# A change to a kernel

A Trainium2 kernel in raw Bass for eight cores. Each change is traced through the code before it is run; then its result is given, and at the end why.

## The inputs

From the reference program:

~~~python
D_MODEL = 1024
BATCH = 4
SEQ = 8192
DEPTH = 1
D_FF = 2816
D_CONV = D_MODEL // 2
D_POOL = D_MODEL - D_CONV
CONV_WIDTH = 31
POOL_WINDOWS = (2, 4, 8, 16)
N_POOL_GROUPS = len(POOL_WINDOWS)
POOL_GROUP = D_POOL // N_POOL_GROUPS
D_IN = 2 * D_CONV + D_POOL
RMS_EPS = 1e-6
LN_EPS = 1e-5
FFN_RES_WEIGHT = 0.5
def setup_inputs(seed: int = 0) -> dict:
    key = jax.random.key(seed)
    ks = jax.random.split(key, 24)
    f32 = jnp.float32
    def nrm(k, shape, fan_in):
        return jax.random.normal(k, shape, f32) * (fan_in ** -0.5)
    def gain(k, n):
        return 1.0 + 0.02 * jax.random.normal(k, (n,), f32)
    def bias(k, n):
        return 0.02 * jax.random.normal(k, (n,), f32)
    return {
        "x": jax.random.normal(ks[0], (BATCH, SEQ, D_MODEL), f32),
        "ffn1_norm": gain(ks[1], D_MODEL),
        "ffn1_w_gate": nrm(ks[2], (D_MODEL, D_FF), D_MODEL),
        "ffn1_w_up": nrm(ks[3], (D_MODEL, D_FF), D_MODEL),
        "ffn1_w_down": nrm(ks[4], (D_FF, D_MODEL), D_FF),
        "mix_norm": gain(ks[5], D_MODEL),
        "w_in": nrm(ks[6], (D_MODEL, D_IN), D_MODEL),
        "conv_dw": nrm(ks[7], (CONV_WIDTH, D_CONV), CONV_WIDTH),
        "conv_dw_b": bias(ks[8], D_CONV),
        "conv_ln_g": gain(ks[9], D_CONV),
        "conv_ln_b": bias(ks[10], D_CONV),
        "conv_pw": nrm(ks[11], (D_CONV, D_CONV), D_CONV),
        "pool_w": nrm(ks[12], (N_POOL_GROUPS, POOL_GROUP, POOL_GROUP), POOL_GROUP),
        "pool_scale": gain(ks[13], D_POOL),
        "w_out": nrm(ks[14], (D_CONV + D_POOL, D_MODEL), D_CONV + D_POOL),
        "ffn2_norm": gain(ks[15], D_MODEL),
        "ffn2_w_gate": nrm(ks[16], (D_MODEL, D_FF), D_MODEL),
        "ffn2_w_up": nrm(ks[17], (D_MODEL, D_FF), D_MODEL),
        "ffn2_w_down": nrm(ks[18], (D_FF, D_MODEL), D_FF),
        "final_norm": gain(ks[19], D_MODEL),
    }
~~~

## The kernel

This version passes the check below. Parts that the changes do not touch are left out, as marked.

~~~python
import numpy as np
import concourse.bass as bass
import concourse.mybir as mybir
from concourse.bass_utils import run_bass_kernel_spmd
F32 = mybir.dt.float32
BF16 = mybir.dt.bfloat16
AF = mybir.ActivationFunctionType
ALU = mybir.AluOpType
D_MODEL = 1024
D_FF = 2816
D_CONV = 512
CONV_W = 31
KC = 8
FCH = 11
CC = 4
HALO = 32
SUBW = 512
TT = 1024
NSLOT = 6
NBANK = 8
NBF = 4
NTMP = 3
NDG = 3
RMS_EPS = 1e-6
LN_EPS = 1e-5
V_FFN1, V_MIX, V_FFN2, V_FIN = 0, 8, 16, 24
V_NORM = (V_FFN1, V_MIX, V_FFN2, V_FIN)
V_CB, V_LNG, V_LNB, V_PSC = 32, 36, 40, 44
V_DW = 48
NV = V_DW + CC * CONV_W
A, B, H = 0, 1, 2
SUB_N = (SUBW, SUBW, HALO)
SUB_SL = (slice(HALO, HALO + SUBW), slice(HALO + SUBW, HALO + TT), slice(0, HALO))
GROUPS = ((0, 4), (4, 4), (8, 3))
class Once:
    def __init__(self, eng):
        self.eng, self.got = eng, {}
    def wait_ge(self, s, v):
        if self.got.get(s.name, 0) < v:
            self.got[s.name] = v
            self.eng.wait_ge(s, v)
def schedule(nt):
    out = []
    pending = []
    def flush():
        out.extend(pending)
        pending.clear()
    def ffn(j, f, subs):
        for s in subs:
            for fc in range(8):
                out.append(("up", j, f, s, fc))
                if s != H and fc == 5:
                    flush()
        for s in subs:
            for fc in range(8, 11):
                out.append(("up", j, f, s, fc))
        for dg in range(2):
            for s in subs:
                for dl in range(4):
                    out.append(("down", j, f, s, 0, dg * 4 + dl))
        for g0, nf in GROUPS:
            for s in subs:
                for fi in range(nf):
                    out.append(("up", j, f, s, FCH + g0 + fi))
        for s in subs:
            for dg in range(2):
                for dl in range(4):
                    out.append(("down", j, f, s, 1, dg * 4 + dl))
                if dg == 0 and s != H:
                    flush()
            if f == 0:
                pending.append(("norm", j, 1, s))
            else:
                out.append(("norm", j, 3, s))
                out.append(("out", j, s))
                if j + 1 < nt:
                    out.append(("load", j + 1, s))
                    pending.append(("norm", j + 1, 0, s))
    for j in range(nt):
        subs = (H, A, B) if j == 0 else (A, B)
        if j == 0:
            for s in subs:
                out.append(("load", 0, s))
            for s in subs:
                out.append(("norm", 0, 0, s))
        ffn(j, 0, subs)
        for s in subs:
            for c in range(CC):
                out.append(("ag", j, s, c))
                if s == A and c == 1:
                    flush()
            for c in range(CC):
                out.append(("p", j, s, c))
            if s == A:
                out.append(("hist", j, A))
        for c in range(CC):
            out.append(("conv", j, A, c))
# ... lines 98 to 109 left out
        for dc in range(KC):
# ... lines 111 to 113 left out
            out.append(("pw", j, B, c))
        for g in range(CC):
            out.append(("pool", j, B, g))
        out.append(("norm", j, 2, A))
        for dc in range(KC):
            out.append(("wo", j, B, dc))
        pending.append(("norm", j, 2, B))
        ffn(j, 1, (A, B))
    flush()
    return out
def bank_table(steps):
    tab = {}
    turns = [0] * NBANK
    held = set()
    at = 0
    def give(lab, hold=False):
        nonlocal at
        while at in held:
            at = (at + 1) % NBANK
        tab[lab] = (at, turns[at])
        turns[at] += 1
        if hold:
            held.add(at)
        at = (at + 1) % NBANK
    for st in steps:
        kind = st[0]
        if kind == "up":
            give(("gate",) + st[1:])
            give(("upm",) + st[1:])
        elif kind == "ag":
            give(("a",) + st[1:])
            give(("g",) + st[1:])
        elif kind == "conv":
            give(st, hold=True)
        elif kind == "evac":
            give(("s1",) + st[1:], hold=True)
            give(("s2",) + st[1:], hold=True)
            for c in range(CC):
                held.discard(tab[("conv",) + st[1:] + (c,)][0])
        elif kind == "ln":
            held.discard(tab[("s1",) + st[1:]][0])
            held.discard(tab[("s2",) + st[1:]][0])
        elif kind in ("norm", "down", "p", "pw", "pool", "wo"):
            give(st)
    return tab
def weight_order(nt):
    out = []
    for j in range(nt):
        for f in (0, 1):
            nm = ("ffn1", "ffn2")[f]
            for half in range(2):
                for g, (g0, nf) in enumerate(GROUPS):
                    fc = half * FCH + g0
                    end = fc + nf - 1
                    out.append((("g", j, f, half, g), nm + "_g", 0, 8, fc * 128, nf * 128, ("gate", j, f, B, end)))
                    out.append((("u", j, f, half, g), nm + "_u", 0, 8, fc * 128, nf * 128, ("upm", j, f, B, end)))
                for dg in range(2):
                    for q, (k0, nk) in enumerate(((0, 8), (8, 3))):
                        out.append((("d", j, f, half, dg, q), nm + "_d", (half * FCH + k0) * 128, nk, dg * 512, 512,
                                    ("down", j, f, B, half, dg * 4 + 3)))
            if f == 0:
                out.append((("wa", j), "w_in", 0, 8, 0, 512, ("a", j, B, 3)))
                out.append((("wg", j), "w_in", 0, 8, 512, 512, ("g", j, B, 3)))
                out.append((("wp", j), "w_in", 0, 8, 1024, 512, ("p", j, B, 3)))
                out.append((("pw", j), "conv_pw", 0, 4, 0, 512, ("pw", j, B, 3)))
                out.append((("pl", j), "pool_w", 0, 4, 0, 128, ("pool", j, B, 3)))
                out.append((("wo", j, 0), "w_out", 0, 8, 0, 512, ("wo", j, B, 3)))
                out.append((("wo", j, 1), "w_out", 0, 8, 512, 512, ("wo", j, B, 7)))
    return out
def build_program(nt=4):
    TOK = nt * TT
    nc = bass.Bass("TRN2", target_bir_lowering=False)
    def din(name, shape):
        return nc.dram_tensor(name, list(shape), F32, kind="ExternalInput").ap()
    xT_d = din("xT", [D_MODEL, HALO + TOK])
    pos_d = din("pos", [128, 16])
    vecs_d = din("vecs", [128, NV])
    ident_d = din("ident", [128, 128])
    W = {}
# ... lines 193 to 197 left out
    W["conv_pw"] = din("conv_pw", [D_CONV, D_CONV])
    W["pool_w"] = din("pool_w", [4 * 128, 128])
    W["w_out"] = din("w_out", [D_MODEL, D_MODEL])
    outT_d = nc.dram_tensor("outT", [D_MODEL, TOK], F32, kind="ExternalOutput").ap()
    WCOLS = HALO + TT
    sb = nc.alloc_sbuf_tensor
    xT = sb("xT_sb", [128, KC, WCOLS], F32)
    hT = sb("hT_sb", [128, KC, WCOLS], BF16)
    actT = sb("actT_sb", [128, FCH, WCOLS], BF16)
    wring = [sb(f"wr{i}", [128, 8, 512], BF16) for i in range(NSLOT)]
    bfr = [sb(f"bfr{i}", [128, SUBW], BF16) for i in range(NBF)]
    tmpf = [sb(f"tmpf{i}", [128, SUBW], F32) for i in range(NTMP)]
    stt = [sb(f"stt{i}", [128, SUBW], F32) for i in range(2)]
    lnM = sb("lnM", [128, SUBW], F32)
    lnV = sb("lnV", [128, SUBW], F32)
    ubuf = [sb(f"ubuf{i}", [128, CC, HALO + SUBW], BF16) for i in range(2)]
    pbuf = [sb(f"pbuf{i}", [128, CC, 16 + SUBW], F32) for i in range(2)]
    psc = [sb(f"psc{i}", [128, 16 + SUBW], F32) for i in range(2)]
    convo = sb("convo", [128, CC, SUBW], F32)
    yb = sb("yb", [128, CC, SUBW], BF16)
    mixed = [sb(f"mixed{i}", [128, SUBW], BF16) for i in range(2)]
    catT = sb("catT", [128, 2 * CC, SUBW], BF16)
    dgr = [sb(f"dgr{i}", [128, 8, 128], BF16) for i in range(NDG)]
    dgp = [sb(f"dgp{i}", [128, 8, 128], BF16) for i in range(NDG)]
    vecs = sb("vecs_sb", [128, NV], F32)
    wh = sb("wh_sb", [128, CC * CONV_W], F32)
    ones = sb("ones_sb", [128, 128], BF16)
    ident = sb("ident_sb", [128, 128], BF16)
    identf = sb("identf_sb", [128, 128], F32)
# ... lines 227 to 229 left out
    fix = sb("fix_sb", [128, 16], F32)
    bank = [nc.alloc_psum_tensor(f"bank{i}", [128, SUBW], F32) for i in range(NBANK)]
    sem = nc.alloc_semaphore
    bank_full = [sem(f"bank_full{i}") for i in range(NBANK)]
    bank_free = [sem(f"bank_free{i}") for i in range(NBANK)]
    w_full = [sem(f"w_full{i}") for i in range(NSLOT)]
    x_in = [[sem(f"x_in{s}_{c}") for c in range(KC)] for s in range(3)]
    x_out = [[sem(f"x_out{s}_{c}") for c in range(KC)] for s in range(2)]
    c_vecs, c_pos, c_ident = sem("c_vecs"), sem("c_pos"), sem("c_ident")
    const_ready = sem("const_ready")
    sq_done = sem("sq_done")
    sq_used = sem("sq_used")
    rstd_done = sem("rstd_done")
    h_done = sem("h_done")
# ... lines 244 to 256 left out
    BANK = bank_table(steps)
    worder = weight_order(nt)
    WN = {w[0]: n for n, w in enumerate(worder)}
    norms = [st for st in steps if st[0] == "norm"]
    NORM = {st: i for i, st in enumerate(norms)}
    SQ = {}
# ... lines 263 to 267 left out
    SQ_USED = {}
# ... lines 269 to 280 left out
    TMP = {}
# ... lines 282 to 288 left out
    HN = {st: i for i, st in enumerate(st for st in norms if st[2] < 3)}
    FIN = {(st[1], st[3]): i for i, st in enumerate(st for st in norms if st[2] == 3)}
    LN = {(st[1], st[2]): i for i, st in enumerate(st for st in steps if st[0] == "ln")}
    HIST = {(st[1], st[2]): i for i, st in enumerate(st for st in steps if st[0] == "hist")}
    def full_of(lab):
        b, u = BANK[lab]
        return bank_full[b], u + 1
    def free_of(lab):
        b, u = BANK[lab]
        return bank_free[b], u + 1
    def tmp_free(k):
        lab = tmp_labels[k - NTMP]
        if lab[0] == "up":
            return free_of(("upm",) + lab[1:])
        if lab[0] == "ag":
            return free_of(("a",) + lab[1:])
        return y_done, LN[(lab[1], lab[2])] * CC + lab[3] + 1
    def h_label(j, n, s):
        return ("norm", j, n, s)
    def x_done(j, n, s, c):
        if n == 0:
            return x_in[s][c], 16 * (j + 1)
        if n == 1:
            return free_of(("down", j, 0, s, 1, c))
        if n == 2:
            return free_of(("wo", j, s, c))
        return free_of(("down", j, 1, s, 1, c))
    def pe_program(t):
        need = Once(t)
        def open_bank(lab):
            b, u = BANK[lab]
            if u:
                need.wait_ge(bank_free[b], u)
            return bank[b], bank_full[b]
        def weights(key):
            n = WN[key]
            need.wait_ge(w_full[n % NSLOT], 16 * (n // NSLOT + 1))
            return wring[n % NSLOT]
        need.wait_ge(const_ready, 4)
        dg_n = [0, 0]
        for st in steps:
            kind, j = st[0], st[1]
            if kind == "norm":
                n = SUB_N[st[3]]
                ps, full = open_bank(st)
                for c in range(KC):
                    q = SQ[st + (c,)]
                    need.wait_ge(sq_done, q + 1)
                    ins = t.matmul(ps[:, 0:n], lhsT=ones[:], rhs=bfr[q % NBF][:, 0:n], start=(c == 0), stop=(c == 7))
                    if c < 7:
# ... lines 339 to 341 left out
            elif kind == "up":
                _, _, f, s, fc = st
                n, sl = SUB_N[s], SUB_SL[s]
                half, r = divmod(fc, FCH)
                g, fi = divmod(r, 4)
                for nm, key in (("gate", "g"), ("upm", "u")):
                    w = weights((key, j, f, half, g))
                    ps, full = open_bank((nm,) + st[1:])
                    need.wait_ge(h_done, KC * (HN[h_label(j, 2 * f, s)] + 1))
                    for k in range(KC):
                        ins = t.matmul(ps[:, 0:n], lhsT=w[:, k, fi * 128:(fi + 1) * 128], rhs=hT[:, k, sl],
                                       start=(k == 0), stop=(k == KC - 1))
                    ins.then_inc(full, 1)
            elif kind == "down":
# ... lines 356 to 360 left out
                ps, full = open_bank(st)
                need.wait_ge(*free_of(("upm", j, f, s, half * FCH + FCH - 1)))
                for fl in range(FCH):
                    w = w0 if fl < 8 else w1
# ... lines 365 to 367 left out
            elif kind == "ag":
                _, _, s, c = st
                n, sl = SUB_N[s], SUB_SL[s]
                for nm, key in (("a", "wa"), ("g", "wg")):
                    w = weights((key, j))
                    ps, full = open_bank((nm,) + st[1:])
                    need.wait_ge(h_done, KC * (HN[h_label(j, 1, s)] + 1))
                    for k in range(KC):
                        ins = t.matmul(ps[:, 0:n], lhsT=w[:, k, c * 128:(c + 1) * 128], rhs=hT[:, k, sl],
# ... lines 377 to 412 left out
            elif kind == "evac":
                p1, full1 = open_bank(("s1",) + st[1:])
                p2, full2 = open_bank(("s2",) + st[1:])
                for c in range(2 * CC):
                    q = SQ[st + (c,)]
                    ps, full = (p1, full1) if c % 2 == 0 else (p2, full2)
                    need.wait_ge(sq_done, q + 1)
                    ins = t.matmul(ps[:], lhsT=ones[:], rhs=bfr[q % NBF][:], start=(c < 2), stop=(c >= 6))
                    if c < 6:
# ... lines 422 to 453 left out
    def act_program(a):
        need = Once(a)
        need.wait_ge(const_ready, 4)
        need.wait_ge(c_vecs, 16)
        for st in steps:
            kind, j = st[0], st[1]
            if kind == "norm":
                _, _, nn, s = st
                n, sl, i = SUB_N[s], SUB_SL[s], NORM[st]
                for c in range(KC):
                    q = SQ[st + (c,)]
                    need.wait_ge(*x_done(j, nn, s, c))
                    if q >= NBF:
                        need.wait_ge(*SQ_USED[q - NBF])
                    a.activation(out=bfr[q % NBF][:, 0:n], in_=xT[:, c, sl], func=AF.Square).then_inc(sq_done, 1)
                need.wait_ge(*full_of(st))
                if i >= 2:
                    old = norms[i - 2]
                    if old[2] < 3:
                        need.wait_ge(h_done, KC * (HN[old] + 1))
                    else:
                        need.wait_ge(fin_done, KC * (FIN[(old[1], old[3])] + 1))
                b = BANK[st][0]
                r = stt[i % 2]
                a.activation(out=r[:, 0:n], in_=bank[b][:, 0:n], func=AF.Ln, scale=1.0 / D_MODEL,
                             bias=epsc[:, 0:1]).then_inc(bank_free[b], 1)
                need.wait_ge(*free_of(st))
                a.activation(out=r[:, 0:n], in_=r[:, 0:n], func=AF.Exp, scale=-0.5).then_inc(rstd_done, 1)
            elif kind == "up":
                n, k = SUB_N[st[3]], TMP[st]
                lab = ("gate",) + st[1:]
                b = BANK[lab][0]
                need.wait_ge(*full_of(lab))
                if k >= NTMP:
                    need.wait_ge(*tmp_free(k))
                a.activation(out=tmpf[k % NTMP][:, 0:n], in_=bank[b][:, 0:n], func=AF.Silu).then_inc(bank_free[b], 1)
            elif kind == "ag":
                n, k = SUB_N[st[2]], TMP[st]
                lab = ("g",) + st[1:]
                b = BANK[lab][0]
                need.wait_ge(*full_of(lab))
                need.wait_ge(*tmp_free(k))
                a.activation(out=tmpf[k % NTMP][:, 0:n], in_=bank[b][:, 0:n], func=AF.Tanh,
                             scale=0.5).then_inc(bank_free[b], 1)
            elif kind == "p":
                _, _, s, c = st
                b = BANK[st][0]
                need.wait_ge(*full_of(st))
                if s == H:
                    a.activation(out=pbuf[0][:, c, 0:16], in_=bank[b][:, 16:32],
                                 func=AF.Identity).then_inc(bank_free[b], 1)
                else:
                    if j > 0:
                        need.wait_ge(mixed_done, (2 * (j - 1) + s + 1) * CC)
                        need.wait_ge(hist_done, 2 * (HIST[(j - 1, s)] + 1))
                    a.activation(out=pbuf[s][:, c, 16:16 + SUBW], in_=bank[b][:],
                                 func=AF.Identity).then_inc(bank_free[b], 1)
            elif kind == "evac":
                s = st[2]
                e = LN[(j, s)]
                for c in range(CC):
                    lab = ("conv", j, s, c)
                    b = BANK[lab][0]
                    need.wait_ge(*full_of(lab))
                    if e > 0:
                        need.wait_ge(ln_t, 2 * CC * e)
                    a.activation(out=convo[:, c, :], in_=bank[b][:], func=AF.Identity,
                                 bias=vecs[:, V_CB + c:V_CB + c + 1]).then_inc(bank_free[b], 1)
                    need.wait_ge(*free_of(lab))
                    q = SQ[st + (2 * c,)]
                    need.wait_ge(*SQ_USED[q - NBF])
                    a.activation(out=bfr[q % NBF][:], in_=convo[:, c, :], func=AF.Copy).then_inc(sq_done, 1)
                    need.wait_ge(*SQ_USED[q + 1 - NBF])
                    a.activation(out=bfr[(q + 1) % NBF][:], in_=convo[:, c, :], func=AF.Square).then_inc(sq_done, 1)
            elif kind == "ln":
                s = st[2]
                e = LN[(j, s)]
                need.wait_ge(*free_of(("s2", j, s)))
                a.activation(out=lnV[:], in_=lnV[:], func=AF.Ln, bias=epsc[:, 1:2]).then_inc(lnv_done, 1)
                need.wait_ge(lnv_done, 2 * e + 1)
                a.activation(out=lnV[:], in_=lnV[:], func=AF.Exp, scale=-0.5).then_inc(lnv_done, 1)
                for c in range(CC):
# ... lines 536 to 539 left out
                    a.activation(out=yb[:, c, :], in_=tmpf[k % NTMP][:], func=AF.Silu,
                                 scale=vecs[:, V_LNG + c:V_LNG + c + 1],
                                 bias=vecs[:, V_LNB + c:V_LNB + c + 1]).then_inc(y_done, 1)
            elif kind == "pw":
                _, _, s, co = st
                b = BANK[st][0]
                need.wait_ge(*full_of(st))
                if (j, s) != (0, A):
                    need.wait_ge(*full_of(("wo", j if s == B else j - 1, A if s == B else B, KC - 1)))
                a.activation(out=catT[:, co, :], in_=bank[b][:], func=AF.Copy).then_inc(bank_free[b], 1)
            elif kind == "pool":
                _, _, s, g = st
                b = BANK[st][0]
                need.wait_ge(*full_of(st))
                a.activation(out=catT[:, CC + g, :], in_=bank[b][:], func=AF.Identity,
                             scale=vecs[:, V_PSC + g:V_PSC + g + 1]).then_inc(bank_free[b], 1)
    def dve_program(v):
        need = Once(v)
# ... lines 558 to 563 left out
        for i in range(2):
            v.memset(psc[i][:], 0.0).then_inc(tree, 1)
            n_tree[0] += 1
        need.wait_ge(c_ident, 16)
        v.tensor_copy(out=ident[:], in_=identf[:]).then_inc(const_ready, 1)
        need.wait_ge(c_vecs, 16)
        v.tensor_scalar(out=wh[:], in0=vecs[:, V_DW:V_DW + CC * CONV_W], scalar1=0.5, scalar2=None,
# ... lines 571 to 577 left out
        need.wait_ge(const_ready, 10)
        def diag(c):
            for j0 in range(0, CONV_W, 8):
                nj = min(8, CONV_W - j0)
                k = dg_n[0]
                dg_n[0] += 1
                if k >= NDG:
                    need.wait_ge(*DG_USED[0][k - NDG])
                wsl = wh[:, c * CONV_W + j0:c * CONV_W + j0 + nj]
                v.tensor_tensor(out=dgr[k % NDG][:, 0:nj, :], in0=ident[:].unsqueeze(1).to_broadcast([128, nj, 128]),
                                in1=wsl.unsqueeze(2).to_broadcast([128, nj, 128]),
                                op=ALU.mult).then_inc(dg_done[0], 1)
        for st in steps:
            kind, j = st[0], st[1]
            if kind == "norm" and st[2] < 3:
# ... lines 593 to 595 left out
                if nn == 0 and j > 0:
                    need.wait_ge(*full_of(("upm", j - 1, 1, s, 2 * FCH - 1)))
                elif nn == 1:
                    need.wait_ge(*full_of(("upm", j, 0, s, 2 * FCH - 1)))
                elif nn == 2:
                    need.wait_ge(*full_of(("p", j, s, CC - 1)))
                for c in range(KC):
                    need.wait_ge(*x_done(j, nn, s, c))
                    col = V_NORM[nn] + c
                    v.scalar_tensor_tensor(out=hT[:, c, sl], in0=xT[:, c, sl], scalar=vecs[:, col:col + 1],
                                           in1=stt[i % 2][:, 0:n], op0=ALU.mult, op1=ALU.mult).then_inc(h_done, 1)
            elif kind == "up":
                _, _, f, s, fc = st
                n, sl, k = SUB_N[s], SUB_SL[s], TMP[st]
                half, fl = divmod(fc, FCH)
                lab = ("upm",) + st[1:]
                b = BANK[lab][0]
                need.wait_ge(*full_of(lab))
                need.wait_ge(*free_of(("gate",) + st[1:]))
                if half == 1:
                    need.wait_ge(*full_of(("down", j, f, s, 0, KC - 1)))
                elif f == 1:
                    need.wait_ge(*full_of(("down", j, 0, s, 1, KC - 1)))
                elif j > 0:
                    need.wait_ge(*full_of(("down", j - 1, 1, s, 1, KC - 1)))
                v.tensor_tensor(out=actT[:, fl, sl], in0=bank[b][:, 0:n], in1=tmpf[k % NTMP][:, 0:n],
                                op=ALU.mult).then_inc(bank_free[b], 1)
            elif kind == "down":
                _, _, f, s, half, dc = st
                n, sl = SUB_N[s], SUB_SL[s]
                b = BANK[st][0]
                need.wait_ge(*full_of(st))
                if half == 1:
                    need.wait_ge(*free_of(("down", j, f, s, 0, dc)))
                elif f == 1:
                    need.wait_ge(*free_of(("wo", j, s, dc)))
                v.scalar_tensor_tensor(out=xT[:, dc, sl], in0=bank[b][:, 0:n], scalar=0.5, in1=xT[:, dc, sl],
                                       op0=ALU.mult, op1=ALU.add).then_inc(bank_free[b], 1)
            elif kind == "ag":
                _, _, s, c = st
                n, k = SUB_N[s], TMP[st]
                b = BANK[("a",) + st[1:]][0]
                need.wait_ge(*full_of(("a",) + st[1:]))
                need.wait_ge(*free_of(("g",) + st[1:]))
                ui = 1 if s == B else 0
                c0 = 0 if s == H else HALO
                if j > 0:
                    need.wait_ge(*full_of(("conv", j - 1, s, c)))
                    need.wait_ge(hist_done, 2 * (HIST[(j - 1, s)] + 1))
                v.scalar_tensor_tensor(out=ubuf[ui][:, c, c0:c0 + n], in0=tmpf[k % NTMP][:, 0:n], scalar=1.0,
                                       in1=bank[b][:, 0:n], op0=ALU.add, op1=ALU.mult).then_inc(bank_free[b], 1)
            elif kind == "conv" and st[3] < 2:
                diag(st[3])
            elif kind == "ln":
                s = st[2]
                e = LN[(j, s)]
                b1, b2 = BANK[("s1", j, s)][0], BANK[("s2", j, s)][0]
                need.wait_ge(*full_of(("s1", j, s)))
                if e > 0:
                    need.wait_ge(ln_t, 2 * CC * e)
# ... lines 656 to 659 left out
                need.wait_ge(lnmv_done, e + 1)
                need.wait_ge(*full_of(("s2", j, s)))
                v.scalar_tensor_tensor(out=lnV[:], in0=bank[b2][:], scalar=1.0 / D_CONV, in1=lnV[:], op0=ALU.mult,
                                       op1=ALU.subtract).then_inc(bank_free[b2], 1)
# ... lines 664 to 676 left out
            elif kind == "pool":
                _, _, s, g = st
                m = (2 * j + s) * CC + g
                L = 16 + SUBW
# ... lines 681 to 697 left out
                if m >= 2:
                    m0 = m - 2
                    need.wait_ge(*full_of(("pool", m0 // (2 * CC), (m0 // CC) % 2, m0 % CC)))
                first = j == 0 and s == A
                ins = v.scalar_tensor_tensor(out=mixed[m % 2][:], in0=src[:, 16:16 + SUBW], scalar=1.0 / 2 ** (g + 1),
                                             in1=pbuf[s][:, g, 16:16 + SUBW], op0=ALU.mult, op1=ALU.subtract)
                ins.then_inc(tree if first else mixed_done, 1)
                if first:
                    n_tree[0] += 1
                    need.wait_ge(tree, n_tree[0])
                    v.tensor_tensor(out=fix[:], in0=src[:, 16:32], in1=rcnt[:, g, :], op=ALU.mult).then_inc(tree, 1)
                    n_tree[0] += 1
                    need.wait_ge(tree, n_tree[0])
                    v.tensor_tensor(out=mixed[m % 2][:, 0:16], in0=fix[:], in1=pbuf[s][:, g, 16:32],
                                    op=ALU.subtract).then_inc(mixed_done, 1)
            elif kind == "wo":
                _, _, s, dc = st
                sl = SUB_SL[s]
                b = BANK[st][0]
                need.wait_ge(*full_of(st))
                need.wait_ge(*free_of(("down", j, 0, s, 1, dc)))
                v.tensor_tensor(out=xT[:, dc, sl], in0=bank[b][:], in1=xT[:, dc, sl],
                                op=ALU.add).then_inc(bank_free[b], 1)
            elif kind == "out":
                s = st[2]
                sl = SUB_SL[s]
                nst = ("norm", j, 3, s)
                need.wait_ge(rstd_done, NORM[nst] + 1)
                for c in range(KC):
                    need.wait_ge(*x_done(j, 3, s, c))
                    v.scalar_tensor_tensor(out=xT[:, c, sl], in0=xT[:, c, sl], scalar=vecs[:, V_FIN + c:V_FIN + c + 1],
                                           in1=stt[NORM[nst] % 2][:], op0=ALU.mult, op1=ALU.mult).then_inc(fin_done, 1)
    DG_USED = ([], [])
    dg_count = [0, 0]
    for st in steps:
        if st[0] == "conv":
            own = 1 if st[3] >= 2 else 0
# ... lines 735 to 740 left out
    def pool_program(p):
        need = Once(p)
        w_n = [0]
        dg_n = [0]
        def load_weights(upto):
            while w_n[0] < min(upto, len(worder)):
                n = w_n[0]
                w_n[0] += 1
                if n >= NSLOT:
                    need.wait_ge(*full_of(worder[n - NSLOT][6]))
                _, name, r0, nk, c0, ncols, _ = worder[n]
                src = W[name][r0:r0 + nk * 128, c0:c0 + ncols].rearrange("(k p) c -> p k c", p=128)
                p.dma_start(out=wring[n % NSLOT][:, 0:nk, 0:ncols], in_=src).then_inc(w_full[n % NSLOT], 16)
        load_weights(NSLOT)
        need.wait_ge(const_ready, 10)
        for st in steps:
            kind, j = st[0], st[1]
            if kind == "hist":
                s = st[2]
                nu = 1 - s
# ... lines 761 to 764 left out
                if s == B or j > 0:
                    jj = j if s == B else j - 1
                    for c in range(CC):
                        need.wait_ge(*full_of(("conv", jj, nu, c)))
                p.tensor_copy(out=ubuf[nu][:, :, 0:HALO], in_=ubuf[s][:, :, SUBW:SUBW + HALO]).then_inc(hist_done, 1)
                for c in range(CC):
                    need.wait_ge(*free_of(("p", j, s, c)))
                if s == B or j > 0:
                    need.wait_ge(mixed_done, (2 * jj + nu + 1) * CC)
                p.tensor_copy(out=pbuf[nu][:, :, 0:16], in_=pbuf[s][:, :, SUBW:SUBW + 16]).then_inc(hist_done, 1)
            elif kind == "conv" and st[3] >= 2:
                _, _, s, c = st
# ... lines 777 to 790 left out
                _, _, f, s, fc = st
                if s == B and fc == 2 * FCH - 1:
                    load_weights(WN[("wp", j)] + 1 if f == 0 else WN[("d", j, 1, 1, 1, 1)] + 3)
        load_weights(len(worder))
    def sp_program(e):
        need = Once(e)
        e.dma_start(out=vecs[:], in_=vecs_d).then_inc(c_vecs, 16)
        e.dma_start(out=posb[:], in_=pos_d).then_inc(c_pos, 16)
        e.dma_start(out=identf[:], in_=ident_d).then_inc(c_ident, 16)
        for st in steps:
            kind, j = st[0], st[1]
            if kind == "load":
                s = st[2]
                n, sl = SUB_N[s], SUB_SL[s]
                d0 = 0 if s == H else HALO + j * TT + s * SUBW
                for c in range(KC):
                    if j > 0:
                        need.wait_ge(x_out[s][c], 16 * j)
                    e.dma_start(out=xT[:, c, sl], in_=xT_d[c * 128:(c + 1) * 128, d0:d0 + n]).then_inc(x_in[s][c], 16)
            elif kind == "out":
                s = st[2]
                t0 = j * TT + s * SUBW
                for c in range(KC):
                    need.wait_ge(fin_done, KC * FIN[(j, s)] + c + 1)
                    e.dma_start(out=outT_d[c * 128:(c + 1) * 128, t0:t0 + SUBW],
                                in_=xT[:, c, SUB_SL[s]]).then_inc(x_out[s][c], 16)
        for s in (A, B):
            for c in range(KC):
                need.wait_ge(x_out[s][c], 16 * nt)
    with nc.Block() as block:
        block.tensor(pe_program)
        block.scalar(act_program)
        block.vector(dve_program)
        block.gpsimd(pool_program)
        block.sync(sp_program)
    return nc
_CACHE = {}
def _pack_vecs(ffn1_norm, mix_norm, ffn2_norm, final_norm, conv_dw_b, conv_ln_g, conv_ln_b, pool_scale, conv_dw):
    v = np.zeros((128, NV), np.float32)
    def put(col, a):
        a = np.asarray(a, np.float32)
        k = a.shape[0] // 128
        v[:, col:col + k] = a.reshape(k, 128).T
# ... lines 834 to 844 left out
def kernel(x, ffn1_norm, ffn1_w_gate, ffn1_w_up, ffn1_w_down, mix_norm, w_in,
# ... lines 846 to 851 left out
    TOK = T // per_b
    ntiles = TOK // TT
    key = ntiles
    if key not in _CACHE:
# ... lines 856 to 888 left out
~~~

## The check

Each version is built for the chip and then run in the instruction-level simulator with its race detector on. The run must end, and the outputs must be finite and agree with the reference within bounds. A version can fail by a data race, a semaphore race, a deadlock, NaN or inf, wrong values, a read of memory that it has not written, or a refusal by the build. The simulator fills memory that was never written with NaN and refuses most reads of bytes that still belong to an earlier tile. The race detector takes semaphore waits and drains, with what follows from them, as order. Queue order serves between TensorE's matmuls and transposes, except in the row-tile case below; on another engine it does not order a compute instruction's write after an earlier compute instruction's read, whatever the distance. It also counts as data races, when nothing orders them, two engines on one PSUM bank and 32-partition quadrant, reads included; two matmuls from different row tiles of one tiling mode into one bank and quadrant; and two Pool instructions in which different Q7 cores both read or both write the same 16 partitions, the cores being counted from each operand's start partition. A wait on an engine's compute instruction covers its earlier compute instructions. Most reads of SBUF or PSUM bytes last written under another tensor's name are refused, padding included.

## Change 1, to the kernel above

~~~diff
--- before.py
+++ after.py
@@ -31,6 +31,8 @@
 A, B, H = 0, 1, 2
 SUB_N = (SUBW, SUBW, HALO)
 SUB_SL = (slice(HALO, HALO + SUBW), slice(HALO + SUBW, HALO + TT), slice(0, HALO))
+NX = 3
+NFIRST = 4
 GROUPS = ((0, 4), (4, 4), (8, 3))
 class Once:
     def __init__(self, eng):
@@ -41,16 +43,18 @@
             self.eng.wait_ge(s, v)
 def schedule(nt):
     out = []
-    pending = []
-    def flush():
+    early, late = [], []
+    def flush(pending):
         out.extend(pending)
         pending.clear()
     def ffn(j, f, subs):
         for s in subs:
             for fc in range(8):
                 out.append(("up", j, f, s, fc))
-                if s != H and fc == 5:
-                    flush()
+                if s == A and fc == 1:
+                    flush(early)
+                if s == A and fc == 5:
+                    flush(late)
         for s in subs:
             for fc in range(8, 11):
                 out.append(("up", j, f, s, fc))
@@ -66,29 +70,40 @@
             for dg in range(2):
                 for dl in range(4):
                     out.append(("down", j, f, s, 1, dg * 4 + dl))
-                if dg == 0 and s != H:
-                    flush()
+                if dg == 0 and s == A and f == 1 and j + 1 < nt:
+                    out.append(("norm", j + 1, 0, A))
+                if dg == 0 and s != A:
+                    flush(late)
             if f == 0:
-                pending.append(("norm", j, 1, s))
+                late.append(("norm", j, 1, s))
+            elif s == A:
+                late.append(("norm", j, 3, A))
+                late.append(("out", j, A))
+                if j + 1 < nt:
+                    late.append(("load", j + 1, B))
             else:
-                out.append(("norm", j, 3, s))
-                out.append(("out", j, s))
+                early.append(("norm", j, 3, B))
+                early.append(("out", j, B))
+                if j + 2 < nt:
+                    early.append(("load", j + 2, A))
                 if j + 1 < nt:
-                    out.append(("load", j + 1, s))
-                    pending.append(("norm", j + 1, 0, s))
+                    late.append(("norm", j + 1, 0, B))
     for j in range(nt):
-        subs = (H, A, B) if j == 0 else (A, B)
+        subs = (A, B, H) if j == 0 else (A, B)
         if j == 0:
             for s in subs:
                 out.append(("load", 0, s))
-            for s in subs:
-                out.append(("norm", 0, 0, s))
+            if nt > 1:
+                out.append(("load", 1, A))
+            out.append(("norm", 0, 0, A))
+            late.append(("norm", 0, 0, B))
+            late.append(("norm", 0, 0, H))
         ffn(j, 0, subs)
         for s in subs:
             for c in range(CC):
                 out.append(("ag", j, s, c))
                 if s == A and c == 1:
-                    flush()
+                    flush(late)
             for c in range(CC):
                 out.append(("p", j, s, c))
             if s == A:
@@ -117,9 +132,9 @@
         out.append(("norm", j, 2, A))
         for dc in range(KC):
             out.append(("wo", j, B, dc))
-        pending.append(("norm", j, 2, B))
+        late.append(("norm", j, 2, B))
         ffn(j, 1, (A, B))
-    flush()
+    flush(early)
     return out
 def bank_table(steps):
     tab = {}
@@ -201,7 +216,8 @@
     outT_d = nc.dram_tensor("outT", [D_MODEL, TOK], F32, kind="ExternalOutput").ap()
     WCOLS = HALO + TT
     sb = nc.alloc_sbuf_tensor
-    xT = sb("xT_sb", [128, KC, WCOLS], F32)
+    xbuf = [sb(f"x{i}_sb", [128, KC, SUBW], F32) for i in range(NX)]
+    xhalo = sb("xh_sb", [128, KC, HALO], F32)
     hT = sb("hT_sb", [128, KC, WCOLS], BF16)
     actT = sb("actT_sb", [128, FCH, WCOLS], BF16)
     wring = [sb(f"wr{i}", [128, 8, 512], BF16) for i in range(NSLOT)]
@@ -213,10 +229,11 @@
     ubuf = [sb(f"ubuf{i}", [128, CC, HALO + SUBW], BF16) for i in range(2)]
     pbuf = [sb(f"pbuf{i}", [128, CC, 16 + SUBW], F32) for i in range(2)]
     psc = [sb(f"psc{i}", [128, 16 + SUBW], F32) for i in range(2)]
-    convo = sb("convo", [128, CC, SUBW], F32)
-    yb = sb("yb", [128, CC, SUBW], BF16)
+    flat = actT[:].rearrange("p k c -> p (k c)")
+    convo = flat[:, 0:2 * CC * SUBW].bitcast(F32).rearrange("p (k c) -> p k c", k=CC)
+    yb = flat[:, 2 * CC * SUBW:3 * CC * SUBW].rearrange("p (k c) -> p k c", k=CC)
+    catT = flat[:, 3 * CC * SUBW:5 * CC * SUBW].rearrange("p (k c) -> p k c", k=2 * CC)
     mixed = [sb(f"mixed{i}", [128, SUBW], BF16) for i in range(2)]
-    catT = sb("catT", [128, 2 * CC, SUBW], BF16)
     dgr = [sb(f"dgr{i}", [128, 8, 128], BF16) for i in range(NDG)]
     dgp = [sb(f"dgp{i}", [128, 8, 128], BF16) for i in range(NDG)]
     vecs = sb("vecs_sb", [128, NV], F32)
@@ -233,8 +250,10 @@
     bank_full = [sem(f"bank_full{i}") for i in range(NBANK)]
     bank_free = [sem(f"bank_free{i}") for i in range(NBANK)]
     w_full = [sem(f"w_full{i}") for i in range(NSLOT)]
-    x_in = [[sem(f"x_in{s}_{c}") for c in range(KC)] for s in range(3)]
-    x_out = [[sem(f"x_out{s}_{c}") for c in range(KC)] for s in range(2)]
+    w_first = [[sem(f"w_first{i}_{q}") for q in range(NFIRST)] for i in range(2)]
+    x_in = [[sem(f"x_in{i}_{c}") for c in range(KC)] for i in range(NX)]
+    xh_in = sem("xh_in")
+    x_out = [[sem(f"x_out{i}_{c}") for c in range(KC)] for i in range(NX)]
     c_vecs, c_pos, c_ident = sem("c_vecs"), sem("c_pos"), sem("c_ident")
     const_ready = sem("const_ready")
     sq_done = sem("sq_done")
@@ -305,9 +324,13 @@
         return y_done, LN[(lab[1], lab[2])] * CC + lab[3] + 1
     def h_label(j, n, s):
         return ("norm", j, n, s)
+    def x_of(j, s):
+        return xhalo if s == H else xbuf[(2 * j + s) % NX]
     def x_done(j, n, s, c):
         if n == 0:
-            return x_in[s][c], 16 * (j + 1)
+            if s == H:
+                return xh_in, 16
+            return x_in[(2 * j + s) % NX][c], 16 * ((2 * j + s) // NX + 1)
         if n == 1:
             return free_of(("down", j, 0, s, 1, c))
         if n == 2:
@@ -320,9 +343,12 @@
             if u:
                 need.wait_ge(bank_free[b], u)
             return bank[b], bank_full[b]
-        def weights(key):
+        def weights(key, fi=NFIRST - 1):
             n = WN[key]
-            need.wait_ge(w_full[n % NSLOT], 16 * (n // NSLOT + 1))
+            if n < 2:
+                need.wait_ge(w_first[n][fi], 16)
+            else:
+                need.wait_ge(w_full[n % NSLOT], 16 * (n // NSLOT + (1 if n % NSLOT > 1 else 0)))
             return wring[n % NSLOT]
         need.wait_ge(const_ready, 4)
         dg_n = [0, 0]
@@ -345,7 +371,7 @@
                 half, r = divmod(fc, FCH)
                 g, fi = divmod(r, 4)
                 for nm, key in (("gate", "g"), ("upm", "u")):
-                    w = weights((key, j, f, half, g))
+                    w = weights((key, j, f, half, g), fi)
                     ps, full = open_bank((nm,) + st[1:])
                     need.wait_ge(h_done, KC * (HN[h_label(j, 2 * f, s)] + 1))
                     for k in range(KC):
@@ -465,7 +491,7 @@
                     need.wait_ge(*x_done(j, nn, s, c))
                     if q >= NBF:
                         need.wait_ge(*SQ_USED[q - NBF])
-                    a.activation(out=bfr[q % NBF][:, 0:n], in_=xT[:, c, sl], func=AF.Square).then_inc(sq_done, 1)
+                    a.activation(out=bfr[q % NBF][:, 0:n], in_=x_of(j, s)[:, c, :], func=AF.Square).then_inc(sq_done, 1)
                 need.wait_ge(*full_of(st))
                 if i >= 2:
                     old = norms[i - 2]
@@ -602,7 +628,7 @@
                 for c in range(KC):
                     need.wait_ge(*x_done(j, nn, s, c))
                     col = V_NORM[nn] + c
-                    v.scalar_tensor_tensor(out=hT[:, c, sl], in0=xT[:, c, sl], scalar=vecs[:, col:col + 1],
+                    v.scalar_tensor_tensor(out=hT[:, c, sl], in0=x_of(j, s)[:, c, :], scalar=vecs[:, col:col + 1],
                                            in1=stt[i % 2][:, 0:n], op0=ALU.mult, op1=ALU.mult).then_inc(h_done, 1)
             elif kind == "up":
                 _, _, f, s, fc = st
@@ -622,14 +648,15 @@
                                 op=ALU.mult).then_inc(bank_free[b], 1)
             elif kind == "down":
                 _, _, f, s, half, dc = st
-                n, sl = SUB_N[s], SUB_SL[s]
+                n = SUB_N[s]
                 b = BANK[st][0]
                 need.wait_ge(*full_of(st))
                 if half == 1:
                     need.wait_ge(*free_of(("down", j, f, s, 0, dc)))
                 elif f == 1:
                     need.wait_ge(*free_of(("wo", j, s, dc)))
-                v.scalar_tensor_tensor(out=xT[:, dc, sl], in0=bank[b][:, 0:n], scalar=0.5, in1=xT[:, dc, sl],
+                xs = x_of(j, s)[:, dc, :]
+                v.scalar_tensor_tensor(out=xs, in0=bank[b][:, 0:n], scalar=0.5, in1=xs,
                                        op0=ALU.mult, op1=ALU.add).then_inc(bank_free[b], 1)
             elif kind == "ag":
                 _, _, s, c = st
@@ -712,20 +739,20 @@
                                     op=ALU.subtract).then_inc(mixed_done, 1)
             elif kind == "wo":
                 _, _, s, dc = st
-                sl = SUB_SL[s]
+                xs = x_of(j, s)[:, dc, :]
                 b = BANK[st][0]
                 need.wait_ge(*full_of(st))
                 need.wait_ge(*free_of(("down", j, 0, s, 1, dc)))
-                v.tensor_tensor(out=xT[:, dc, sl], in0=bank[b][:], in1=xT[:, dc, sl],
+                v.tensor_tensor(out=xs, in0=bank[b][:], in1=xs,
                                 op=ALU.add).then_inc(bank_free[b], 1)
             elif kind == "out":
                 s = st[2]
-                sl = SUB_SL[s]
+                xs = x_of(j, s)
                 nst = ("norm", j, 3, s)
                 need.wait_ge(rstd_done, NORM[nst] + 1)
                 for c in range(KC):
                     need.wait_ge(*x_done(j, 3, s, c))
-                    v.scalar_tensor_tensor(out=xT[:, c, sl], in0=xT[:, c, sl], scalar=vecs[:, V_FIN + c:V_FIN + c + 1],
+                    v.scalar_tensor_tensor(out=xs[:, c, :], in0=xs[:, c, :], scalar=vecs[:, V_FIN + c:V_FIN + c + 1],
                                            in1=stt[NORM[nst] % 2][:], op0=ALU.mult, op1=ALU.mult).then_inc(fin_done, 1)
     DG_USED = ([], [])
     dg_count = [0, 0]
@@ -751,6 +778,19 @@
                 _, name, r0, nk, c0, ncols, _ = worder[n]
                 src = W[name][r0:r0 + nk * 128, c0:c0 + ncols].rearrange("(k p) c -> p k c", p=128)
                 p.dma_start(out=wring[n % NSLOT][:, 0:nk, 0:ncols], in_=src).then_inc(w_full[n % NSLOT], 16)
+        def first_weights(piece):
+            cols = slice(piece * 128, (piece + 1) * 128)
+            for n, name in enumerate(("ffn1_g", "ffn1_u")):
+                src = W[name][:, cols].rearrange("(k p) c -> p k c", p=128)
+                p.dma_start(out=wring[n][:, :, cols], in_=src).then_inc(w_first[n][piece], 16)
+        first_weights(0)
+        for c in range(KC):
+            need.wait_ge(x_in[0][c], 16)
+        for piece in range(1, NFIRST):
+            first_weights(piece)
+        w_n[0] = 2
+        for c in range(KC):
+            need.wait_ge(x_in[1][c], 16)
         load_weights(NSLOT)
         need.wait_ge(const_ready, 10)
         for st in steps:
@@ -794,29 +834,41 @@
         load_weights(len(worder))
     def sp_program(e):
         need = Once(e)
+        e.dma_start(out=identf[:], in_=ident_d).then_inc(c_ident, 16)
         e.dma_start(out=vecs[:], in_=vecs_d).then_inc(c_vecs, 16)
         e.dma_start(out=posb[:], in_=pos_d).then_inc(c_pos, 16)
-        e.dma_start(out=identf[:], in_=ident_d).then_inc(c_ident, 16)
         for st in steps:
             kind, j = st[0], st[1]
             if kind == "load":
                 s = st[2]
-                n, sl = SUB_N[s], SUB_SL[s]
-                d0 = 0 if s == H else HALO + j * TT + s * SUBW
+                i, turn = (2 * j + s) % NX, (2 * j + s) // NX
+                if s == H:
+                    for piece in range(NFIRST):
+                        need.wait_ge(w_first[1][piece], 16)
+                    e.dma_start(out=xhalo[:], in_=xT_d[:, 0:HALO].rearrange("(k p) c -> p k c", p=128)).then_inc(xh_in, 16)
+                    continue
+                if j == 0 and s == B:
+                    for piece in range(NFIRST):
+                        need.wait_ge(w_first[1][piece], 16)
+                if j == 1 and s == A:
+                    need.wait_ge(*full_of(("down", 0, 0, B, 0, 0)))
+                d0 = HALO + j * TT + s * SUBW
                 for c in range(KC):
-                    if j > 0:
-                        need.wait_ge(x_out[s][c], 16 * j)
-                    e.dma_start(out=xT[:, c, sl], in_=xT_d[c * 128:(c + 1) * 128, d0:d0 + n]).then_inc(x_in[s][c], 16)
+                    if turn > 0:
+                        need.wait_ge(x_out[i][c], 16 * turn)
+                    e.dma_start(out=xbuf[i][:, c, :],
+                                in_=xT_d[c * 128:(c + 1) * 128, d0:d0 + SUBW]).then_inc(x_in[i][c], 16)
             elif kind == "out":
                 s = st[2]
+                i = (2 * j + s) % NX
                 t0 = j * TT + s * SUBW
                 for c in range(KC):
                     need.wait_ge(fin_done, KC * FIN[(j, s)] + c + 1)
                     e.dma_start(out=outT_d[c * 128:(c + 1) * 128, t0:t0 + SUBW],
-                                in_=xT[:, c, SUB_SL[s]]).then_inc(x_out[s][c], 16)
-        for s in (A, B):
+                                in_=xbuf[i][:, c, :]).then_inc(x_out[i][c], 16)
+        for i in range(NX):
             for c in range(KC):
-                need.wait_ge(x_out[s][c], 16 * nt)
+                need.wait_ge(x_out[i][c], 16 * ((2 * nt - 1 - i) // NX + 1))
     with nc.Block() as block:
         block.tensor(pe_program)
         block.scalar(act_program)
~~~

### Trace

1. The hunks in order.
   - Constants: `NX = 3` and `NFIRST = 4` are added.
   - `schedule`: `pending` is split into `early` and `late`. Tile 0's order goes from `(H, A, B)` to `(A, B, H)`, norms, outs and loads move, and the end becomes `flush(early)`.
   - Buffers: `xT` becomes three `xbuf` tensors plus `xhalo`. `convo`, `yb` and `catT` become views of `actT`.
   - Semaphores: `w_first`, `xh_in`, and `x_in`/`x_out` indexed by slot.
   - `x_of` and `x_done` index by slot; `weights` gets a first-piece form with new `w_full` thresholds.
   - Norm, down, wo and out use `x_of`.
   - Pool: `first_weights`, waits on `x_in`, and `w_n[0] = 2`.
   - SP: constants reordered, loads and stores by slot, new final waits.
   - `bank_table` and `weight_order` are not changed by the diff.

2. x slots. Subtile number is `2*j + s`, slot is that number mod 3, turn is that number div 3. For nt = 4 the subtiles are 0..7. Slot 0 holds 0, 3, 6; slot 1 holds 1, 4, 7; slot 2 holds 2, 5. Is a reload issued before the store of the old user? `("load", j + 1, B)` is number 2j+3, the slot of (j, A), and follows `("out", j, A)`. `("load", j + 2, A)` is number 2j+4, the slot of (j, B), and follows `("out", j, B)`. `need.wait_ge(x_out[i][c], 16 * turn)` counts each earlier use once. The final counts `(2*nt-1-i)//NX+1` are 3, 3, 2 for i = 0, 1, 2, which agrees.

3. Queue contents at the end. In tile 3's last FFN, `late` gets norm 3 A and out A, flushed at B with `dg == 0`. `early` gets norm 3 B and out B, emitted by the final flush. Nothing is lost. In tile 0, norm B and norm H go out at A, fc 5, before the ups of B and H, so each `h_done` threshold has a producer ahead of it.

4. Startup waits. Pool issues piece 0, then waits for `x_in[0]`, whose loads SP issues with no wait. Pool then issues pieces 1 to 3 and waits for `x_in[1]`; SP waits for `w_first[1]` before B's load, and those pieces are already issued. SP's wait for `full_of(("down", 0, 0, B, 0, 0))` comes after the constants and the loads of A, B and H, all that this down needs from SP. No cycle appears.

5. `w_full` counts. Slots 0 and 1 lose their first use to `w_first`, so n = 6 expects `16 * (1 + 0)` = 16, and n = 12 expects 32. Slot 2 with n = 2 expects 16 and n = 8 expects 32. These match the increments. The column pieces are 128 wide, and `fi` of 0..3 selects the matching semaphore.

6. Aliased views. `actT` has 11 × 1056 = 11616 bf16 elements per partition; `convo` takes 0..4095, `yb` 4096..6143, `catT` 6144..10239, so all fit. Could evac's write meet a down matmul's read? ACT waits `full_of(lab)` of a conv, which PE issues after every down of that FFN; the Trainium skill's TensorE page says matmuls complete in program order. In the other direction, DVE's `actT` write waits for the `upm` full, which follows the wo matmuls of B on PE. DVE's reads of `convo` feed `tmpf`, which ACT turns into `yb` before PE's pw, so the same wait reaches them if the unprinted ln and pw waits are the usual ones.

7. Halo order in the mixer. H's `ag` now writes `ubuf[0][:, c, 0:32]` after A's. Does conv A follow it? PE's conv lines are left out. By `bank_table`, H's `ag` takes eight banks from x, H's `p` takes x..x+3, and conv 0..3 takes x+4..x+7, formerly a2, g2, a3, g3 of H. An `open_bank` at conv 0 would wait for DVE's a2, and at conv 2 for a3, which orders the chunks. That depends on an unprinted call. For `pbuf[0]`, the order of H's p before pool A also passes through unprinted steps, so neither is settled from here.

8. Weight slots in tile 0. Who reads a slot last, and what does the next DMA wait for? `weight_order` names `("gate", j, f, B, end)` as the release of a gate block. Before the change B was last in `(H, A, B)`, so B's fill covered H and A. Now `for s in subs: for fc in range(8)` with `(A, B, H)` gives PE the order A 0..7, B 0..7, H 0..7.
   - Entry n = 0 is `("g", 0, 0, 0, 0)` in `wring[0]`, released by `("gate", 0, 0, B, 3)`.
   - Entry n = 6 is `("d", 0, 0, 0, 0, 0)`, `ffn1_d`, also in `wring[0]`, all eight blocks by 512 columns.
   - Pool runs `need.wait_ge(*full_of(worder[n - NSLOT][6]))`, that is B's gate 3, and then starts the DMA.
   - PE's H gate for fc 0..3 reads `w[:, k, fi * 128:(fi + 1) * 128]` from `wring[0]` after B's fc 4..7.

9. Does any other wait close step 8? For H, `weights` with n = 0 waits for `w_first[0][fi]` at 16, long reached, and `Once` does not even issue it again. H's `h_done` and bank waits concern norms and PSUM, not the slot DMA. On Pool, the printed waits before n = 6 are the `x_in` waits, `const_ready`, and the release itself; none names an H matmul. Part of the step loop is left out, but n = 6 has to be loaded by `load_weights`, whose wait is printed in full. Could Pool be made to reach that call only after H? The down steps need n = 6, yet they follow H on PE and do not hold Pool back. The printed call at `("up", 0, 0, B, 21)` sits behind no hist step in tile 0's first FFN, so the walk reaches it early.

10. How the timing falls. After B's gate 3, PE still has the upm of fc 3 and then fc 4..7, 72 matmuls of 512 columns. At about 216 ns each (the isolated warm gap in the Trainium skill's TensorE page) this is roughly 15 µs, room for the down weights to land before H's gate. H would then multiply by down weights, so halo values would be wrong as well. But the DMA write and the PE reads have no order whatever the timing, so the access conflict is the first thing a detector reports.

11. Extent. The same holds for `wring[1]` with the upm of B, for n = 2 and 3 (release at fc 7), and for `wa` and `wg`, released by B's c 3 while H's `ag` reads them afterwards. Down weights, released by B's `("down", 0, 0, B, half, dg * 4 + 3)`, precede H's downs as well.

12. Space and semaphores. `xbuf` plus `xhalo` take 3 × 16384 + 1024 = 50176 bytes per partition against 33792, while `convo`, `yb` and `catT` give back 8192 + 4096 + 8192 = 20480. The total shrinks by 4096. The semaphores grow by 8 `w_first`, 1 `xh_in` less the change in `x_in` (24 to 24), and 8 `x_out`, which is 17 in all.

13. Weighing. The slot count, the x ring and the aliasing close on printed lines or lean on usual ones, and the two halo orders of step 7 stay open. The weight release at B while H reads last is printed in full and present on every schedule. Wrong halo values would follow from it, but an unordered DMA write against matmul reads of `wring[0]` is met first. The forecast is a data race.

Verdict before the run: it fails with a data race (chance of passing: 4 in 100).

### Result

The version failed with a data race.

~~~text
RaceCondition: Single-core race (core 0)
READ(wr0) without proper synchronization with prior op WRITE(wr0) that updates w_full0 to 16, but this READ only waited on w_full0 >= 0. The prior op is SDMA packets on SWDGE queue 0 (qPoolDynamic) engines 0,1,2,3,4,5,6,7,8,9,10,11,12,13,14,15 (#12 on engine 0).
Prior Instruction I-19750 :  PL DMACopy out=[dt.bfloat16@wr0_set:[[4096, 128], [512, 8], [1, 512]]] in=[dt.float32@ffn1_w_down_set:[[1024, 128], [131072, 8], [1, 512]]] queue=qPoolDynamic mode=Copy oob_is_err=True cce_op=AluOpType.bypass single_packet=False ant_dge_precooked=False  update:S[w_full0]+=16
Current Instruction I-392 :  PE Matmult out=[dt.float32@bank3_set:[[512, 128], [1, 32]]] in=[dt.bfloat16@hT_sb_set:[[8448, 128], [1, 32]], dt.bfloat16@wr0_set:[[4096, 128], [1, 128]]] start_tensor_calc=True stop_tensor_calc=False tile_size=(128, 128) tile_position=(0, 0) 
~~~

## Trying a fix

Step 8 found this. The prior op is n = 6, `ffn1_w_down` into `wr0`; I-392 is H's first gate matmul, 32 columns, with `w_full0` needed only at 0. PE must finish B last, so `(A, H, B)` mends every B-labelled release at once, step 11's included.

~~~diff
--- before.py
+++ after.py
@@ -90,5 +90,5 @@
                     late.append(("norm", j + 1, 0, B))
     for j in range(nt):
-        subs = (A, B, H) if j == 0 else (A, B)
+        subs = (A, H, B) if j == 0 else (A, B)
         if j == 0:
             for s in subs:
~~~

B's release labels again follow all of H's reads on PE, while A still starts first. H's norm is emitted at A's fc 5, before H's matmuls need it, and its load needs only pieces Pool has already been free to issue. DVE's `ag` of B waits for ACT's tanh, which follows H's `p`, so pool A is ordered too. No space or semaphore is added. The left-out conv, ln and pw waits, now beside aliased buffers, carry the remaining risk. Chance of passing: 87 in 100.

The patched version passed the check.

The run confirms that the fault is gone: in tile 0 PE reaches B after H, so B's labels name the last reader again. The patch adds no wait, and A still starts first. Given up is B ahead of H, in the loads as on PE. The norms keep B before H, so H's `h_done` wait also covers B's norm; swapping those two `late.append` lines was not tried. The patched version was not run on a chip.

## Why change 1 failed

The rule comes from the code: Pool may overwrite a slot once the matmul that `weight_order` names has completed, so that matmul must come after every other reader of the slot on PE, unless another wait holds the overwrite back. The release lines did not change. Before the change, `(H, A, B)` protected them, since B read last and matmuls complete in program order. A chip would be exposed too: the Trainium skill's overview calls unsynchronised access to the same memory a real hazard. H could multiply by down weights (not run).

The trace in hindsight. The forecast was right, and steps 8 and 9 decided it. Recounts hold: 72 matmuls at 216 ns are 15.55 µs, 17 added semaphores, 4096 bytes less. Step 11's list is incomplete: n = 4 and 5 (fc 8 to 10), the second half's gate and up blocks n = 10 to 15 (fc 11 to 21) and `wp` were also released at B before H; in the patched version B follows H for these as well. For `wa`, `wg` and `wp` (n = 20 to 22) step 11 is not settled: their slots are overwritten by n = 26 to 28, and whether Pool reaches those loads before H's reads rests on left-out lines of its step loop, since the printed call at B's fc 21 stops at `wp`. Step 7's two halo orders and parts of step 6 rested on left-out lines. The patched version puts H before B, so its pass leaves step 7's question about `(A, B, H)` unsettled; for the order it has, B's `ag` on DVE follows ACT's `p` of H on printed lines. The aliased views of step 6 are unchanged in it and the check finds no fault in them, which says nothing of a chip. Step 10's wrong halo values were not run.

To carry over. When a change reorders the consumers of a weight ring, check that each slot's release still names the last reader in the new order or a matmul after it, or that another wait orders the overwrite after that reader, first tile included.
